# A change to a kernel

A Trainium2 kernel in raw Bass. Each change is traced through the code before it is run; then its result is given, and at the end why.

## The inputs

From the reference program:

~~~python
D_MODEL = 2048
BATCH = 1
SEQ = 1024
DEPTH = 1
D_MIX = D_MODEL
HEAD_DIM = 64
RWKV_WIDTH = D_MIX // 2
RWKV_HEADS = RWKV_WIDTH // HEAD_DIM
DECAY_LORA = 64
ICLR_LORA = 64
ATTN_WIDTH = D_MIX - RWKV_WIDTH
ATTN_Q_HEADS = ATTN_WIDTH // HEAD_DIM
GQA_GROUP = 8
ATTN_KV_HEADS = ATTN_Q_HEADS // GQA_GROUP
KV_WIDTH = ATTN_KV_HEADS * HEAD_DIM
WINDOW = 128
BLOCK = 128
RMS_EPS = 1e-5
LNX_EPS = 64e-5
NEG_INF = -1e30
RWKV_COLS = 4 * RWKV_WIDTH + DECAY_LORA + ICLR_LORA
ATTN_COLS = 2 * ATTN_WIDTH + 2 * KV_WIDTH
IN_COLS = RWKV_COLS + ATTN_COLS
kernel_name = "hymba_rwkv7_swa_sink_alibi_block"
_drawn_inputs = setup_inputs
def setup_inputs(seed: int = 0) -> dict:
    key = jax.random.key(seed)
    ks = jax.random.split(key, 20)
    f32 = jnp.float32
    L = DEPTH
    x = jax.random.normal(ks[0], (BATCH, SEQ, D_MODEL), f32)
    norm_gain = 1.0 + 0.05 * jax.random.normal(ks[1], (L, D_MODEL), f32)
    w_in = jax.random.normal(ks[2], (L, D_MODEL, IN_COLS), f32) * D_MODEL ** -0.5
    mu_rwkv = jax.random.uniform(ks[3], (L, RWKV_COLS), f32)
    w0 = jax.random.uniform(ks[4], (L, RWKV_WIDTH), f32, minval=-4.0, maxval=1.0)
    w_up = jax.random.normal(ks[5], (L, DECAY_LORA, RWKV_WIDTH), f32) * 0.5 * DECAY_LORA ** -0.5
    a0 = 0.5 * jax.random.normal(ks[6], (L, RWKV_WIDTH), f32)
    a_up = jax.random.normal(ks[7], (L, ICLR_LORA, RWKV_WIDTH), f32) * 0.5 * ICLR_LORA ** -0.5
    k_k = 0.85 + 0.05 * jax.random.normal(ks[8], (L, RWKV_WIDTH), f32)
    k_a = 1.0 + 0.05 * jax.random.normal(ks[9], (L, RWKV_WIDTH), f32)
    r_k = -0.04 + 0.02 * jax.random.normal(ks[10], (L, RWKV_HEADS, HEAD_DIM), f32)
    lnx_gain = 1.0 + 0.05 * jax.random.normal(ks[11], (L, RWKV_WIDTH), f32)
    lnx_bias = 0.01 * jax.random.normal(ks[12], (L, RWKV_WIDTH), f32)
    attn_sinks = 0.5 * jax.random.normal(ks[13], (L, ATTN_Q_HEADS), f32)
    w_out = jax.random.normal(ks[14], (L, D_MIX, D_MODEL), f32) * D_MIX ** -0.5
    final_gain = 1.0 + 0.05 * jax.random.normal(ks[15], (D_MODEL,), f32)
    return {"x": x, "norm_gain": norm_gain, "w_in": w_in, "mu_rwkv": mu_rwkv, "w0": w0,
            "w_up": w_up, "a0": a0, "a_up": a_up, "k_k": k_k, "k_a": k_a, "r_k": r_k,
            "lnx_gain": lnx_gain, "lnx_bias": lnx_bias, "attn_sinks": attn_sinks,
            "w_out": w_out, "final_gain": final_gain}
def setup_inputs(seed=0):
    import zlib
    import numpy as np
    out = dict(_drawn_inputs(seed))
    spreads = {}
    factors = {'w_up': 4.345,
     'k_k': 32.098,
     'k_a': 3.496,
     'r_k': 4.218,
     'lnx_gain': 3.563,
     'lnx_bias': 26.272,
     'attn_sinks': 6.888}
    for name, (base, spread) in spreads.items():
        noise = np.random.default_rng([zlib.crc32(name.encode()), seed]).standard_normal(out[name].shape)
        drawn = base * np.exp(spread * noise) if base else spread * noise
        out[name] = __import__('jax').numpy.asarray(drawn.astype(out[name].dtype))
    for name, factor in factors.items():
        out[name] = (out[name] * factor).astype(out[name].dtype)
    return out
~~~

## The kernel

This version passes the check below. Parts that the changes do not touch are left out, as marked.

~~~python
import math
from contextlib import ExitStack
import concourse.bass as bass
import numpy as np
from concourse import mybir
from concourse.bass import ds
F32 = mybir.dt.float32
F32R = mybir.dt.float32r
U8 = mybir.dt.uint8
ALU = mybir.AluOpType
ACT = mybir.ActivationFunctionType
AX = mybir.AxisListType.X
P = 128
T = 1024
D = 2048
KC = D // P
HD = 64
# ... lines 18 to 26 left out
BT = 128
NB = T // BT
NC_ = T // C
SUB = 16
HALF = T // 2
# ... lines 32 to 46 left out
def constants():
# ... lines 48 to 53 left out
    s, u = r % C, np.arange(C)[None, :]
    t["amask"] = np.concatenate([s <= u, s < u, s < u, s <= u], axis=1)
    for m in (16, 32):
        t[f"m{m}"] = (r // (2 * m) == c // (2 * m)) & (r % (2 * m) >= m) & (c % (2 * m) < m)
    key = np.arange(2 * BT)[None, :]
    d = BT + r - key
    t["dist"] = np.where((d >= 0) & (d < BT), d, 1e33)
    t["head_of"] = (r // HD == np.arange(2)[None, :])
    return np.concatenate([t[n].astype(np.float32) for n in CONSTS], axis=1)
def after(n, per, k):
    return n * per + k
def stage_a(nc, io, scr, pc_all, consts):
# ... lines 66 to 73 stand in the diff
        w_hi = [sb(f"w_hi{i}", [P, KH * P], F32R) for i in range(2)]
        w_lo = [sb(f"w_lo{i}", [P, KH * P], F32R) for i in range(2)]
        rms = sb("rms", [P, T])
        keep = sb("keep", [P, T], U8)
        lora = sb("lora", [P, T])
        raw = sb("raw", [P, T + 1])
        r = sb("r", [P, T])
        k = sb("k", [P, T])
        v = sb("v", [P, T])
        g = sb("g", [P, T])
        s1 = sb("s1", [P, T])
        s2 = sb("s2", [P, T])
# ... lines 86 to 92 left out
        inv2 = sb("inv2", [P, 2 * NB])
        eps = sb("eps", [P, 1])
        cst = consts
# ... lines 96 to 98 left out
        psum = ctx.enter_context(nc.psum_tensor("psum_a", [P, 8, HALF], F32))
# ... lines 100 to 144 left out
        with nc.Block() as block:
            @block.sync
            def _(sp):
                def load_half(t, half, first):
                    if not first:
                        if half == 0:
                            sp.wait_ge(w_ready[1], t)
                        else:
                            sp.wait_ge(w_ready[0], t + 1)
                    elif half == 1:
                        sp.wait_ge(w_ready[0], 1)
                    sp.dma_start(w_raw[:], io["w_in"][ds(t, 1), half].rearrange("a p n -> (a p) n")
                                 ).then_inc(w_landed, 16)
                sp.dma_start(par1[:], io["par1"]).then_inc(par_landed, 16)
                sp.dma_start(cst[:], io["consts"]).then_inc(par_landed, 16)
                sp.dma_start(par[:], io["par"]).then_inc(par_landed, 16)
                load_half(0, 0, True)
                for c in range(KC):
                    if c == 2:
                        load_half(0, 1, True)
                    if c >= 4:
                        sp.wait_ge(x_ready, c - 3)
                        sp.wait_ge(x_squared, c - 3)
                    sp.dma_start(x_in[c % 4][:], io["x_t"][c]).then_inc(x_landed[c % 4], 16)
                with sp.Fori(1, TILES) as t:
# ... lines 170 to 172 left out
            def _(pool):
                def store(n, name, src):
                    pool.wait_ge(made[name], after(n, 1, 1))
                    pool.sem_inc(stores_begun, 1)
                    if name in ("K", "B", "R", "KK"):
                        dst = scr["KB" if name in ("K", "B") else "QR"]
                        dst = dst[:, :, ds(n, 1)].rearrange("b p j s t -> p (b j) s t")
                        src = src[:].rearrange("p (b s t) -> p b s t", b=NB, s=2)
                        dst = dst[:, :, 0:4:3, :] if name in ("K", "R") else dst[:, :, 1:3, :]
                    else:
                        dst = scr[name][:, :, ds(n, 1)].rearrange("b p j t -> p (b j) t")
                        src = src.rearrange("p (b t) -> p b t", b=NB)
                    if name in ("K", "R"):
                        for c in range(2):
                            pool.dma_start(dst[:, :, c], src[:, :, c]).then_inc(stored[name], 16)
                    else:
                        if name in ("KK", "B"):
                            dst = dst.rearrange("p b s t -> p b (s t)")
                            src = src.rearrange("p b s t -> p b (s t)")
                        pool.dma_start(dst, src).then_inc(stored[name], 16)
                def pair(n, first):
# ... lines 194 to 196 left out
                    pool.dma_start(lora_up[:], io["lora_up"][ds(n, 1)].rearrange("a p n -> (a p) n")
# ... lines 198 to 208 left out
                for i in range(2):
                    pool.wait_ge(kv_made, i + 1)
                    pool.dma_start(scr["KVA"][i], raw[:, 1:T + 1]).then_inc(kv_stored, 16)
# ... lines 212 to 219 left out
            def _(act):
                def high_half(t, half, first=False):
                    act.wait_ge(w_landed, 32 * t + 16 * (half + 1))
                    if not first:
                        act.wait_ge(w_used[half], t)
                    nc.scalar.activation(w_hi[half][:], w_raw[:], ACT.Copy).then_inc(w_high[half], 1)
                def p(n, name):
                    return par[:, ds(n, 1), PAR.index(name)]
                act.wait_ge(par_landed, 48)
                high_half(0, 0, True)
                for c in range(KC):
                    if c == 2:
                        high_half(0, 1, True)
# ... lines 233 to 236 left out
                    nc.scalar.activation(x_hi[:, c], x_in[c % 4][:], ACT.Copy,
                                         scale=par1[:, c:c + 1]).then_inc(x_high, 1)
                high_half(1, 0)
                high_half(1, 1)
# ... lines 241 to 244 left out
                high_half(2, 0)
                high_half(2, 1)
                def pair(n, first):
                    t = TP * n + PRO
                    high_half(t, 0)
                    high_half(t, 1)
# ... lines 251 to 260 left out
                    high_half(t + 1, 0)
# ... lines 262 to 265 left out
                    high_half(t + 1, 1)
                    high_half(t + 2, 0)
                    high_half(t + 2, 1)
# ... lines 269 to 271 left out
                    for i in (3, 4):
                        high_half(t + i, 0)
                        high_half(t + i, 1)
# ... lines 275 to 277 left out
                    high_half(t + 5, 0)
                    high_half(t + 5, 1)
# ... lines 280 to 285 left out
            def _(dve):
# ... lines 287 to 291 left out
                def low_half(t, half):
                    dve.wait_ge(w_high[half], t + 1)
                    nc.vector.tensor_tensor(w_lo[half][:], w_raw[:], w_hi[half][:].bitcast(F32),
                                            ALU.subtract).then_inc(w_ready[half], 1)
                def p(n, name):
                    return par[:, ds(n, 1), PAR.index(name)]
                def read_tile(t, dst, scale=None):
                    dve.wait_ge(tile_done, t + 1)
                    src = banks(2 * _parity(t))
                    if scale is None:
                        ins = nc.vector.tensor_tensor(dst, src, rms[:], ALU.mult)
                    else:
                        ins = nc.vector.scalar_tensor_tensor(dst, src, scale, rms[:], ALU.mult, ALU.mult)
# ... lines 305 to 312 left out
                def shift(dst, mu):
                    then(nc.vector.tensor_tensor(dst, raw[:, 0:T], raw[:, 1:T + 1], ALU.subtract))
# ... lines 315 to 321 left out
                low_half(0, 0)
                dve.wait_ge(par_landed, 48)
                for c in range(KC):
                    if c == 2:
                        low_half(0, 1)
                    dve.wait_ge(x_high, c + 1)
                    nc.vector.scalar_tensor_tensor(x_lo[:, c], x_in[c % 4][:], par1[:, c:c + 1],
                                                   x_hi[:, c].bitcast(F32), ALU.mult, ALU.subtract
# ... lines 330 to 337 left out
                low_half(1, 0)
                low_half(1, 1)
# ... lines 340 to 343 left out
                low_half(2, 0)
                low_half(2, 1)
# ... lines 346 to 348 left out
                def pair(n, first):
                    t = TP * n + PRO
                    low_half(t, 0)
                    low_half(t, 1)
# ... lines 353 to 370 left out
                    low_half(t + 1, 0)
                    low_half(t + 1, 1)
# ... lines 373 to 377 left out
                    low_half(t + 2, 0)
                    low_half(t + 2, 1)
# ... lines 380 to 386 left out
                    nc.vector.tensor_copy(pc_all[:, ds(n, 1)].rearrange("p a c -> p (a c)"),
# ... lines 388 to 392 left out
                    then(nc.vector.tensor_scalar(a[:], a[:], 1.0, p(n, "k_a"), ALU.subtract, ALU.mult))
# ... lines 394 to 396 left out
                    low_half(t + 3, 0)
# ... lines 398 to 403 left out
                    low_half(t + 3, 1)
# ... lines 405 to 410 left out
                    then(nc.vector.tensor_scalar(inv2[:], psum[:, 4, 0:2 * NB], 1e-24, None, ALU.max))
                    then(nc.vector.reciprocal(inv2[:], inv2[:]))
                    spread = grow[:].rearrange("p (b d) -> p b d", d=HD)
                    then(nc.vector.tensor_copy(spread, inv2[:].unsqueeze(2).broadcast_to([P, 2 * NB, HD])))
                    dve.sem_inc(inv_ready, 1)
                    low_half(t + 4, 0)
                    low_half(t + 4, 1)
# ... lines 418 to 422 left out
                    low_half(t + 5, 0)
# ... lines 424 to 440 left out
                    low_half(t + 5, 1)
# ... lines 442 to 460 left out
            def _(pe):
                def project(t, parity, pace=False, reuse=True):
                    if reuse:
                        pe.wait_ge(tile_read, t - 1)
                    for half in range(2):
                        pe.wait_ge(w_ready[half], t + 1)
                        for kk in range(KH):
# ... lines 468 to 470 left out
                            cols = slice(kk * P, (kk + 1) * P)
                            for wt, xt in ((w_hi, x_hi), (w_hi, x_lo), (w_lo, x_hi)):
                                for h in range(2):
                                    mm = nc.tensor.matmul(
                                        psum[:, 2 * parity + h], wt[half][:, cols],
                                        xt[:, c, h * HALF:(h + 1) * HALF],
# ... lines 477 to 481 left out
                def const(name):
                    return cst[:, slice(*CONSTS[name])]
                project(0, 0, pace=True, reuse=False)
                pe.wait_ge(x_summed, KC)
                for h in range(2):
                    mm = nc.tensor.matmul(psum[:, 4 + h], const("mean"), acc[:, h * HALF:(h + 1) * HALF],
# ... lines 488 to 491 left out
                def pair(n, first):
# ... lines 493 to 500 left out
                    for i in range(2):
                        rows = slice(i * LORA, (i + 1) * LORA)
                        for h in range(2):
                            mm = nc.tensor.matmul(psum[:, 4 + 2 * i + h], lora_up[rows, :],
                                                  lora[rows, h * HALF:(h + 1) * HALF],
# ... lines 506 to 512 left out
                    for b_ in range(NB):
# ... lines 514 to 518 left out
                    for b_ in range(NB):
                        mm = nc.tensor.matmul(banks(4)[:, b_ * P:(b_ + 1) * P],
                                              grow[:, b_ * P:(b_ + 1) * P], const("ident"),
                                              start=True, stop=True)
                    mm.then_inc(norm_done, 1)
                    pe.wait_ge(rkr_ready, after(n, 1, 1))
                    pe.wait_ge(sigma_a, after(n, 1, 1))
                    for h in range(2):
                        mm = nc.tensor.matmul(psum[:, 6 + h], const("same_head"),
                                              s1[:, h * HALF:(h + 1) * HALF], start=True, stop=True)
                    mm.then_inc(bonus_done, 1)
                    project(t + 4, 1)
                    project(t + 5, 0)
# ... lines 532 to 537 stand in the diff
            return ctx.enter_context(nc.sbuf_tensor("b_" + name, shape, dt))
        def sem(name):
            return ctx.enter_context(nc.semaphore("b_" + name))
        kb = sb("kb", [P, PAIRS, 4 * C])
        qr = sb("qr", [P, PAIRS, 4 * C])
        qr_s = sb("qr_s", [P, PAIRS, 4 * C])
        vt = sb("vt", [P, PAIRS, BT])
        gs = sb("gs", [P, PAIRS, BT])
        bs = sb("bs", [P, PAIRS, BT])
        q = sb("q", [P, PAIRS, BT])
        sa = sb("sa", [P, PAIRS, BT])
        kw = sb("kw", [P, 2, 2 * BT])
        vw = sb("vw", [P, 2 * BT])
# ... lines 551 to 571 left out
        score = [sb(f"score{i}", [P, 4, 2 * BT]) for i in range(2)]
# ... lines 573 to 579 left out
        psum = ctx.enter_context(nc.psum_tensor("psum_b", [P, 8, HALF], F32))
        SCORE, PRODUCT, TURNED_P, U, F, ZY = (0, 1), (2, 3), (2, 3), 4, 5, (6, 7)
# ... lines 582 to 613 left out
        def const(name):
            return cst[:, slice(*CONSTS[name])]
        def many(ap, n):
            return ap.unsqueeze(1).broadcast_to([P, n, ap.shape[1]])
        def sides(c):
            u = C if c == 0 else 0
            return slice(u, u + C), slice(C - u, 2 * C - u)
# ... lines 621 to 625 left out
        def inversion_order():
            order = [("Y", 0), ("Y", 1)]
            for g in range(GROUPS):
                order += [("D", g), ("DT", g)]
                if g + 2 < GROUPS:
                    order.append(("Y", g + 2))
            order += [("Y2", 0), ("Y2", 1)]
            for g in range(GROUPS):
                order.append(("DT2", g))
                if g + 2 < GROUPS:
                    order.append(("Y2", g + 2))
# ... lines 637 to 646 left out
        with nc.Block() as block:
            def rounds(engine, round_, count=None):
                round_(0, 0, True, False)
                base = count[0] + count[1] if count else 0
                with engine.Fori(0, NB // 2 - 1) as m:
# ... lines 652 to 657 left out
                if count:
                    count[0], count[1] = base + (NB - 2) * count[2], 0
                round_(NB - 1, 1, False, True)
            @block.sync
            def _(sp):
                def load(n, name, dst, src):
                    sp.dma_start(dst, src).then_inc(landed[name], 16)
                def need(semaphore, value):
                    sp.wait_ge(semaphore, value)
                    sp.sem_inc(apart, 1)
                def whole(name, n):
                    return scr[name][ds(n, 1)].rearrange("a p j t -> (a p) j t")
                def whole4(name, n):
                    return scr[name][ds(n, 1)].rearrange("a p j s t -> (a p) j (s t)")
# ... lines 672 to 675 left out
                def load_attention(n, first=False):
                    load(n, "q", q[:], whole("Q", n))
                    if first:
                        window, cols = slice(0, BT), slice(BT, 2 * BT)
                    else:
                        window, cols = ds((n - 1) * BT, 2 * BT), slice(0, 2 * BT)
                    for i in range(2):
                        load(n, "kw", kw[i * HD:(i + 1) * HD, :, cols],
                             scr["KVA"][0, :, window].rearrange("(h d) t -> d h t", h=2))
                    load(n, "vw", vw[:, cols], scr["KVA"][1, :, window])
                def blocks_out(n, parity, first=False):
# ... lines 687 to 689 left out
                    for i in range(P // SUB):
                        rows = slice(i * SUB, (i + 1) * SUB)
                        sp.dma_start(scr["L"][i].rearrange("h s t -> s h t"),
# ... lines 693 to 696 left out
                    sp.dma_start(sub_l[:], scr["L"].rearrange("i h s t -> (i h) s t")).then_inc(l_in, 16)
                def blocks_back(n, first=False):
                    need(sub_done, after(n, 1, 1))
                    sp.dma_start(scr["X"].rearrange("i h a s t -> (i h) a s t"), sub_x[:]).then_inc(x_out, 16)
# ... lines 701 to 706 left out
                    for i in range(P // SUB):
                        rows = slice(i * SUB, (i + 1) * SUB)
                        sp.dma_start(x16[rows, :, :, i * SUB:(i + 1) * SUB].rearrange("s h a t -> s (h a) t"),
                                     scr["X"][i].rearrange("h a s t -> s (h a) t")).then_inc(x_in, 16)
# ... lines 711 to 729 left out
                sp.dma_start(sinks[:], io["sinks"]).then_inc(sinks_landed, 16)
# ... lines 731 to 735 left out
                rounds(sp, round_)
            @block.gpsimd
            def _(pool):
# ... lines 739 to 743 left out
                def inverses(n, first=False):
# ... lines 745 to 749 left out
                    for s in range(SUB - 1):
# ... lines 751 to 756 left out
                        then(nc.gpsimd.tensor_tensor(rows, rows, t, ALU.subtract))
# ... lines 758 to 768 left out
                def round_(n, parity, first, last):
# ... lines 770 to 778 left out
                    for c in range(2):
# ... lines 780 to 785 left out
                        pc = pc_all[:, :, ds(2 * n + c, 1)]
                        for i in range(2):
                            half = slice(i * HD, (i + 1) * HD)
                            then(nc.gpsimd.tensor_tensor(state_d[half], state[half, :, i],
                                                         pc[half].broadcast_to([HD, PAIRS, HD]), ALU.mult))
                        pool.sem_inc(decayed, 1)
                    if not last:
                        inverses(n + 1)
                then(nc.gpsimd.memset(sub_ident[:], 0.0))
                then(nc.gpsimd.affine_select(sub_ident[:], sub_ident[:], pattern=[[1, SUB], [-1, SUB]],
                                             compare_op=ALU.not_equal, fill=1.0, base=0,
                                             channel_multiplier=0))
                then(nc.gpsimd.memset(sub_x[:], 0.0))
                then(nc.gpsimd.memset(state[:], 0.0))
                then(nc.gpsimd.memset(x16[:], 0.0))
                pool.sem_inc(inited, 1)
                inverses(0, True)
                rounds(pool, round_, count)
                head_norm(NB)
            @block.scalar
            def _(act):
                def copy(dst, src, scale=1.0):
                    return nc.scalar.activation(dst, src, ACT.Copy, scale=scale)
                def exponentials(n, first, i):
                    lo = BT if first else 0
                    act.wait_ge(negmax, after(n, 4, i + 1))
                    for hh in range(4):
                        at = 4 * i + hh
                        s = score[i % 2][:, hh, lo:]
                        nc.scalar.activation(s, s, ACT.Exp, bias=top[:, 1, at:at + 1],
                                             accum_out=top[:, 2, at:at + 1])
                    heads = slice(4 * i, 4 * i + 4)
                    nc.scalar.activation(top[:, 3, heads], part[:, heads], ACT.Exp).then_inc(p_ready, 1)
                def turned_p(n, first, i):
# ... lines 820 to 823 left out
                def mix_out(n, group):
                    return scr["MIX"][ds(n, 1), :, group * PAIRS:(group + 1) * PAIRS].rearrange(
# ... lines 826 to 841 left out
                def rows_out(n, c):
                    _, vs = sides(c)
                    for i in range(2):
                        act.wait_ge(y_full, after(n, 4, 2 * c + i + 1))
                        src = psum[vs, ZY[i]].rearrange("p (h d) -> p h d", d=HD)
                        copy(y[vs, 8 * i:8 * i + 8], src).then_inc(y_read, 1)
# ... lines 848 to 886 left out
                squares(NB)
                roots(NB)
                act.wait_ge(mix_ready, NB)
                act.dma_start(mix_out(NB - 1, 0), mix[:]).then_inc(mix_stored, 16)
                act.wait_ge(mix_stored, 16 * (NB + 1))
                act.wait_ge(mixa_stored, 16 * NB)
            @block.vector
            def _(dve):
# ... lines 895 to 912 left out
                def gated(n):
# ... lines 914 to 916 left out
                    for i in range(2):
                        dve.wait_ge(yt_full, after(n - 1, 2, i + 1))
                        js = slice(4 * i, 4 * i + 4)
                        then(nc.vector.tensor_tensor(mix[:, js], psum[:, 4 + i].rearrange("p (j t) -> p j t", t=BT),
# ... lines 921 to 924 left out
                def softmax_scores(n, first, i):
                    lo = BT if first else 0
                    w = 2 * BT - lo
                    for par_ in range(2):
                        dve.wait_ge(s_full, after(n, 8, 2 * i + par_ + 1))
                        for jj in range(2):
                            hh = 2 * par_ + jj
                            slope = 2.0 ** (-8.0 * (quad_head(i, hh) + 1) / HEADS)
                            src = psum[:, SCORE[par_], jj * w:(jj + 1) * w]
                            ins = nc.vector.scalar_tensor_tensor(
                                score[i % 2][:, hh, lo:], const("dist")[:, lo:], -slope, src,
# ... lines 936 to 938 left out
                    heads = slice(4 * i, 4 * i + 4)
                    then(nc.vector.tensor_reduce(top[:, 0, heads], score[i % 2][:, :, lo:], AX, ALU.max))
                    then(nc.vector.scalar_tensor_tensor(top[:, 1, heads], top[:, 0, heads], -1.0,
                                                        neg_sinks[:, heads], ALU.mult, ALU.min))
                    then(nc.vector.tensor_tensor(part[:, heads], top[:, 1, heads], neg_sinks[:, heads],
                                                 ALU.subtract))
                    dve.sem_inc(negmax, 1)
                def outputs(n, i):
                    heads = slice(4 * i, 4 * i + 4)
# ... lines 948 to 966 left out
                def level(n, i):
                    kind, g = ORDER[i]
                    hs = slice(4 * g, 4 * g + 4)
                    dve.wait_ge(lev_full, after(n, LEV, i + 1))
                    src = psum[:, lev_bank(i)].rearrange("p (h t) -> p h t", t=P)
                    if kind in ("Y", "Y2"):
                        mask = const("m16" if kind == "Y" else "m32")
                        ins = nc.vector.tensor_tensor(ym[:, hs], src, many(mask, 4), ALU.mult)
                    elif kind == "D":
                        ins = nc.vector.tensor_tensor(x32[:, hs], x16[:, hs, 0], src, ALU.subtract)
                    elif kind == "DT":
                        ins = nc.vector.tensor_tensor(xt[:, hs], x16[:, hs, 1], src, ALU.subtract)
                    else:
                        ins = nc.vector.tensor_tensor(xt[:, hs], xt[:, hs], src, ALU.subtract)
# ... lines 981 to 989 left out
                def new_state(n, c):
                    pc = pc_all[:, :, ds(2 * n + c, 1)]
# ... lines 992 to 996 left out
                    for i in range(2):
                        half = slice(i * HD, (i + 1) * HD)
# ... lines 999 to 1001 left out
                def round_(n, parity, first, last):
# ... lines 1003 to 1036 left out
                    for i in range(2):
                        js = slice(4 * i, 4 * i + 4)
                        dve.wait_ge(ot_full, after(n, 2, i + 1))
                        then(nc.vector.tensor_tensor(mix_a[:, js], psum[:, ZY[i]].rearrange("p (j t) -> p j t", t=BT),
# ... lines 1041 to 1051 left out
                mean(NB)
                variance(NB)
                deviation(NB)
                gated(NB)
            @block.tensor
            def _(pe):
                ident = const("ident")
                def turn(dst, src):
                    return nc.tensor.transpose(dst, src, ident)
# ... lines 1061 to 1075 left out
                def scores(n, first, i):
                    lo = BT if first else 0
                    w = 2 * BT - lo
                    if i >= 1:
                        pe.wait_ge(s_read, after(n, 4, i))
                    for par_ in range(2):
                        rows = slice(par_ * HD, (par_ + 1) * HD)
                        for jj in range(2):
                            j = 2 * i + jj
                            mm = nc.tensor.matmul(psum[:, SCORE[par_], jj * w:(jj + 1) * w], q[rows, j],
                                                  kw[rows, j // 4, lo:], start=True, stop=True)
                        mm.then_inc(s_full, 1)
                def turn_p(n, first, i, m):
# ... lines 1089 to 1092 left out
                    for hh in (2 * m, 2 * m + 1):
                        for wnd in ((1,) if first else (0, 1)):
                            mm = turn(psum[:, TURNED_P[m], at:at + P], score[i % 2][:, hh, wnd * BT:(wnd + 1) * BT])
# ... lines 1096 to 1112 left out
                def products(n, g):
# ... lines 1114 to 1119 left out
                    for jj in range(2):
                        j = 2 * g + jj
                        for c in range(2):
                            for par_ in range(2):
                                rows = slice(par_ * HD, (par_ + 1) * HD)
# ... lines 1125 to 1157 left out
                def z(n, c, am):
                    us, _ = sides(c)
                    cols = slice(c * P, (c + 1) * P)
# ... lines 1161 to 1189 left out
                def f(n, c):
                    if c == 1:
                        pe.wait_ge(o_read, after(n, 4, 2))
                    for i in range(2):
                        pe.wait_ge(u_read, after(n, 4, 2 * c + i + 1))
                        for hh in range(8):
                            h = 8 * i + hh
                            half = slice((h % 2) * HD, (h % 2 + 1) * HD)
# ... lines 1198 to 1210 left out
                def round_(n, parity, first, last):
# ... lines 1212 to 1229 left out
                    if not first:
                        turn(psum[:, TURNED_P[0], 0:P], vw[:, 0:BT])
                    turn(psum[:, TURNED_P[0], P:2 * P], vw[:, BT:]).then_inc(va_full, 1)
# ... lines 1233 to 1284 left out
                                      o[:, 2 * j:2 * j + 2].rearrange("p h d -> p (h d)"))
                        mm.then_inc(ot_full, 1)
                pe.wait_ge(inited, 2)
                for g in range(GROUPS):
                    products(0, g)
                rounds(pe, round_)
                pe.wait_ge(u_read, 4 * NB)
                pe.wait_ge(state_read, 2 * NB)
                turn_y(NB)
def stage_c(nc, io, scr, cst):
    with ExitStack() as ctx:
        def sb(name, shape, dt=F32):
# ... lines 1297 to 1303 stand in the diff
        w_hi = [sb(f"w_hi{i}", [P, KH * P], F32R) for i in range(2)]
        w_lo = [sb(f"w_lo{i}", [P, KH * P], F32R) for i in range(2)]
        x_in = sb("x_in", [P, HALF])
        xn = sb("xn", [P, KC, HALF])
        sq = sb("sq", [P, HALF])
        acc = sb("acc", [P, HALF])
        rms = sb("rms", [P, HALF])
        gain = sb("gain", [P, KC])
# ... lines 1312 to 1318 stand in the diff
        w_high = [sem(f"w_high{i}") for i in range(2)]
        w_ready = [sem(f"w_ready{i}") for i in range(2)]
        w_used = [sem(f"w_used{i}") for i in range(2)]
        x_landed = sem("x_landed")
        tile_done, tile_read = sem("tile_done"), sem("tile_read")
        squared, summed, gained = sem("squared"), sem("summed"), sem("gained")
        mean_done, rooted, rms_ready = sem("mean_done"), sem("rooted"), sem("rms_ready")
        scaled_pool, scaled_dve = sem("scaled_pool"), sem("scaled_dve")
        out_stored = [sem(f"out_stored{i}") for i in range(4)]
        inited = sem("inited")
        BY_DVE = (4, 10)
        GROUP = 2
        LAST = 2 * KC - 1
        with nc.Block() as block:
            @block.sync
            def _(sp):
                def load_half(s, t, half, first=False):
                    if not first:
                        sp.wait_ge(w_ready[half], s)
                    sp.dma_start(w_raw[half][:], io["w_out"][ds(t, 1), half].rearrange("a p n -> (a p) n")
                                 ).then_inc(w_landed[half], 16)
                def load_x(s, t, h, first=False):
                    if not first:
                        sp.wait_ge(tile_read, s)
# ... lines 1343 to 1364 stand in the diff
                        for half in range(2):
                            load_half(KC, 0, half)
                        load_x(KC, 0, 1)
                        first = 1
                    else:
                        for half in range(2):
                            load_half(1, 1, half)
                        load_mix_2(0)
                        load_mix_2(1)
                        load_x(1, 1, 0)
                        first = 2
                    with sp.Fori(first, KC) as t:
# ... lines 1377 to 1381 left out
                for t in range(0, KC, GROUP):
                    if t < BY_DVE[1]:
                        sp.wait_ge(scaled_dve, BY_DVE[0] + t // GROUP + 1)
                    else:
                        sp.wait_ge(scaled_pool, KC - BY_DVE[0] + (t - BY_DVE[1]) // GROUP + 1)
                    sp.dma_start(io["out"][t:t + GROUP, :, HALF:].rearrange("k p n -> p k n"),
                                 xn[:, t:t + GROUP]).then_inc(out_stored[3], 16)
                sp.wait_ge(out_stored[3], 16 * KC // GROUP)
            @block.scalar
            def _(act):
                def high_half(s, half, first=False):
                    act.wait_ge(w_landed[half], 16 * (s + 1))
                    if not first:
# ... lines 1395 to 1405 stand in the diff
                    if not first:
                        act.wait_ge(summed, s)
                    tile = xn[:, ds(t, 1)].rearrange("p a t -> p (a t)")
                    nc.scalar.activation(sq[:], tile, ACT.Square).then_inc(squared, 1)
                    act.wait_ge(squared, s + 1)
                    nc.scalar.activation(tile, tile, ACT.Copy, scale=gain[:, ds(t, 1)]).then_inc(gained, 1)
                def root(h):
                    act.wait_ge(mean_done, h + 1)
                    nc.scalar.activation(rms[:], psum[:, 4], ACT.Sqrt, bias=eps[:, 0:1]).then_inc(rooted, 1)
# ... lines 1415 to 1423 stand in the diff
                        high_half(s, 0)
                        high_half(s, 1)
                        square(s - 1, KC - 1)
                        root(0)
                    high_half(s + 1, 0)
                    high_half(s + 1, 1)
                    if h == 0:
                        mix_high_2(0)
                        mix_high_2(1)
                    square(s, 0, first=(h == 0))
                    with act.Fori(2, KC) as t:
                        high_half(s + t, 0)
                        high_half(s + t, 1)
                        if h == 0:
                            mix_high_2(t)
                        square(s + t - 1, t - 1)
                square(LAST, KC - 1)
                root(1)
            @block.vector
            def _(dve):
                def low_half(s, half):
                    dve.wait_ge(w_high[half], s + 1)
                    nc.vector.tensor_tensor(w_lo[half][:], w_raw[half][:], w_hi[half][:].bitcast(F32),
# ... lines 1447 to 1458 stand in the diff
                    if h == 1:
                        which = min(t, 2) if isinstance(t, int) else 2
                        dve.wait_ge(out_stored[which], 16 * (1, 1, KC - 2)[which])
                    nc.vector.tensor_tensor(xn[:, ds(t, 1)].rearrange("p a t -> p (a t)"), psum[:, bank],
                                            x_in[:], ALU.add).then_inc(tile_read, 1)
                def invert(h):
                    dve.wait_ge(rooted, h + 1)
# ... lines 1466 to 1474 stand in the diff
                        low_half(s, 0)
                        low_half(s, 1)
                        add(s - 1, KC - 1, 1, 0)
                        invert(0)
                        dve.wait_ge(rms_ready, 1)
                        dve.wait_ge(gained, KC)
                        for t in range(BY_DVE[0]):
                            nc.vector.tensor_tensor(xn[:, t], xn[:, t], rms[:], ALU.mult).then_inc(scaled_dve, 1)
                    low_half(s + 1, 0)
                    low_half(s + 1, 1)
                    if h == 0:
                        mix_low_2(0)
                        mix_low_2(1)
                    add(s, 0, 0, h)
                    if h == 1:
                        low_half(s + 2, 0)
                        low_half(s + 2, 1)
                        add(s + 1, 1, 1, h)
                        low_half(s + 3, 0)
                        low_half(s + 3, 1)
                        add(s + 2, 2, 0, h)
                    with dve.Fori(1 + h, KC // 2) as m:
                        for i in range(2):
                            low_half(s + 2 * m + i, 0)
                            low_half(s + 2 * m + i, 1)
# ... lines 1500 to 1506 left out
                for t in range(0, BY_DVE[1], GROUP):
                    group = xn[:, t:t + GROUP]
                    nc.vector.tensor_tensor(group, group, rms[:].unsqueeze(1).broadcast_to([P, GROUP, HALF]),
                                            ALU.mult).then_inc(scaled_dve, 1)
            @block.gpsimd
            def _(pool):
# ... lines 1513 to 1520 left out
                def scale(t, n=1):
                    group = xn[:, t:t + n]
                    nc.gpsimd.tensor_tensor(group, group, rms[:].unsqueeze(1).broadcast_to([P, n, HALF]),
                                            ALU.mult).then_inc(scaled_pool, 1)
                def store(t):
# ... lines 1526 to 1529 left out
                    pool.dma_start(io["out"][t, :, 0:HALF], xn[:, t]).then_inc(out_stored[min(t, 2)], 16)
# ... lines 1531 to 1548 left out
                pool.wait_ge(gained, 2 * KC)
                for t in range(BY_DVE[1], KC, GROUP):
                    scale(t, GROUP)
                for i, n in enumerate((1, 1, KC - 2)):
                    pool.wait_ge(out_stored[i], 16 * n)
            @block.tensor
            def _(pe):
                def project(s, bank, h, pace=False, between=None):
                    if between is not None or not pace:
                        pe.wait_ge(tile_read, s - 1)
                    for half in range(2):
                        pe.wait_ge(w_ready[half], s + 1)
# ... lines 1561 to 1567 stand in the diff
                                                      start=(c == 0 and wt is w_hi and mt is m_hi),
                                                      stop=(c == KC - 1 and wt is w_lo))
                        mm.then_inc(w_used[half], 1)
                        if half == 0 and between is not None:
                            between()
                    pe.wait_ge(w_used[1], s + 1)
                    pe.sem_inc(tile_done, 1)
                def mean(h):
                    pe.wait_ge(summed, (h + 1) * KC)
                    nc.tensor.matmul(psum[:, 4], cst[:, slice(*CONSTS["mean"])], acc[:],
                                     start=True, stop=True).then_inc(mean_done, 1)
                for h in range(2):
# ... lines 1580 to 1586 stand in the diff
                        project(s + 1, 1, 1)
                    with pe.Fori(1, KC // 2) as m:
                        project(s + 2 * m, 0, h)
                        project(s + 2 * m + 1, 1, h)
                mean(1)
SCRATCH = {
    "KB": (NB, P, PAIRS, 4, C), "QR": (NB, P, PAIRS, 4, C),
    "V": (NB, P, PAIRS, BT), "GS": (NB, P, PAIRS, BT), "BS": (NB, P, PAIRS, BT),
    "Q": (NB, P, PAIRS, BT), "SA": (NB, P, PAIRS, BT),
    "KVA": (2, P, T), "MIX": (NB, P, KC, BT),
    "L": (P // SUB, HEADS, SUB, SUB), "X": (P // SUB, HEADS, 2, SUB, SUB),
}
# ... lines 1599 to 1620 left out
        "x_t": x_t,
        "w_in": tiles(a["w_in"][0], starts),
        "w_out": tiles(a["w_out"][0], range(0, D, P)),
        "par": par,
        "par1": np.concatenate([channels(a["norm_gain"][0], KC), mu[3 * RW:3 * RW + 2 * LORA, None]], axis=1),
        "final_gain": channels(a["final_gain"], KC),
        "sinks": np.broadcast_to(a["attn_sinks"][0, quads], (P, HEADS)),
        "lora_up": lora_up,
        "consts": constants(),
    }
    return {n: np.ascontiguousarray(v) for n, v in out.items()}
def program(nc, io, scr):
    with ExitStack() as ctx:
        pc_all = ctx.enter_context(nc.sbuf_tensor("pc_all", [P, PAIRS, NC_], F32))
        cst = ctx.enter_context(nc.sbuf_tensor("cst", [P, CONST_COLS], F32))
        stage_a(nc, io, scr, pc_all, cst)
        stage_b(nc, io, scr, pc_all, cst)
        stage_c(nc, io, scr, cst)
def kernel(**inputs):
    from concourse import bacc
    from concourse.bass_utils import run_bass_kernel_spmd
    nc = bacc.Bacc("TRN2", target_bir_lowering=False, num_devices=1)
    arrays = {f"in_{name}": a for name, a in layout(inputs).items()}
    io = {name: nc.dram_tensor(f"in_{name}", arrays[f"in_{name}"].shape, F32, kind="ExternalInput").ap()
          for name in (n[3:] for n in arrays)}
    scr = {name: nc.dram_tensor(f"scratch_{name}", shape, F32).ap() for name, shape in SCRATCH.items()}
    io["out"] = nc.dram_tensor("out", (KC, P, T), F32, kind="ExternalOutput").ap()
    program(nc, io, scr)
    r = run_bass_kernel_spmd(nc, [arrays], core_ids=[0])
    return np.ascontiguousarray(np.asarray(r.results[0]["out"]).reshape(D, T).T)[None]
~~~

## The check

Each version is built for the chip and then run in the instruction-level simulator with its race detector on. The run must end, and the outputs must be finite and agree with the reference within bounds. A version can fail by a data race, a semaphore race, a deadlock, NaN or inf, wrong values, a read of memory that it has not written, or a refusal by the build. The simulator fills memory that was never written with NaN and refuses most reads of bytes that still belong to an earlier tile. The race detector takes semaphore waits and drains, with what follows from them, as order. Queue order serves between TensorE's matmuls and transposes, except in the row-tile case below; on another engine it does not order a compute instruction's write after an earlier compute instruction's read, whatever the distance. It also counts as data races, when nothing orders them, two engines on one PSUM bank and 32-partition quadrant, reads included; two matmuls from different row tiles of one tiling mode into one bank and quadrant; and two Pool instructions in which different Q7 cores both read or both write the same 16 partitions, the cores being counted from each operand's start partition. A wait on an engine's compute instruction covers its earlier compute instructions. Most reads of SBUF or PSUM bytes last written under another tensor's name are refused, padding included.

## Change 1, to the kernel above

~~~diff
--- before.py
+++ after.py
@@ -66,8 +66,10 @@
     with ExitStack() as ctx:
         def sb(name, shape, dt=F32):
             return ctx.enter_context(nc.sbuf_tensor("a_" + name, shape, dt))
+        semaphores = []
         def sem(name):
-            return ctx.enter_context(nc.semaphore(name))
+            semaphores.append(nc.alloc_semaphore(name))
+            return semaphores[-1]
         x_hi = sb("x_hi", [P, KC, T], F32R)
         x_lo = sb("x_lo", [P, KC, T], F32R)
         w_raw = sb("w_raw", [P, KH * P])
@@ -532,6 +534,7 @@
                 pair(0, True)
                 with pe.Fori(1, PAIRS) as n:
                     pair(n, False)
+        nc.clear_and_free_semaphores(semaphores)
 def stage_b(nc, io, scr, pc_all, cst):
     with ExitStack() as ctx:
         def sb(name, shape, dt=F32):
@@ -1297,7 +1300,7 @@
             return ctx.enter_context(nc.sbuf_tensor("c_" + name, shape, dt))
         def sem(name):
             return ctx.enter_context(nc.semaphore("c_" + name))
-        m_in = [sb(f"m_in{i}", [P, HALF]) for i in range(4)]
+        m_in = sb("m_in", [P, HALF])
         m_hi = sb("m_hi", [P, 2, KC, HALF], F32R)
         m_lo = sb("m_lo", [P, 2, KC, HALF], F32R)
         w_raw = [sb(f"w_raw{i}", [P, KH * P]) for i in range(2)]
@@ -1312,7 +1315,7 @@
         eps = sb("eps", [P, 1])
         psum = ctx.enter_context(nc.psum_tensor("psum_c", [P, 8, HALF], F32))
         gain_landed = sem("gain_landed")
-        m_landed = [sem(f"m_landed{i}") for i in range(4)]
+        m_landed = [sem(f"m_landed{i}") for i in range(KC // 2)]
         m2_landed = sem("m2_landed")
         m_high, m_ready = sem("m_high"), sem("m_ready")
         w_landed = [sem(f"w_landed{i}") for i in range(2)]
@@ -1343,22 +1346,22 @@
                     sp.dma_start(x_in[:], io["x_t"][ds(t, 1), :, h * HALF:(h + 1) * HALF]
                                  .rearrange("a p n -> (a p) n")).then_inc(x_landed, 16)
                 def load_mix(i):
-                    if i >= 4:
-                        sp.wait_ge(m_ready, i - 3)
-                    src = scr["MIX"][0:NB // 2, :, i].rearrange("b p t -> p b t")
-                    sp.dma_start(m_in[i % 4][:].rearrange("p (b t) -> p b t", t=BT), src
-                                 ).then_inc(m_landed[i % 4], 16)
+                    for k in (2 * i, 2 * i + 1):
+                        src = scr["MIX"][0:NB // 2, :, k].rearrange("b p t -> p b t")
+                        sp.dma_start(xn[:, k].rearrange("p (b t) -> p b t", t=BT), src
+                                     ).then_inc(m_landed[i], 16)
                 sp.dma_start(gain[:], io["final_gain"]).then_inc(gain_landed, 16)
                 def load_mix_2(k):
-                    sp.wait_ge(m_ready, KC + k)
+                    if not isinstance(k, int) or k > 0:
+                        sp.wait_ge(m_ready, KC // 2 + k)
                     src = scr["MIX"][NB // 2:, :, ds(k, 1)].rearrange("b p c t -> p (b c) t")
-                    sp.dma_start(m_in[0][:].rearrange("p (b t) -> p b t", t=BT), src).then_inc(m2_landed, 16)
-                for i in range(4):
-                    load_mix(i)
+                    sp.dma_start(m_in[:].rearrange("p (b t) -> p b t", t=BT), src).then_inc(m2_landed, 16)
                 load_half(0, 0, 0, True)
-                for i in range(4, KC):
+                for i in range(3):
                     load_mix(i)
                 load_half(0, 0, 1, True)
+                for i in range(3, KC // 2):
+                    load_mix(i)
                 load_x(0, 0, 0, True)
                 for h in range(2):
                     if h == 1:
@@ -1395,11 +1398,12 @@
                         act.wait_ge(w_used[half], s)
                     nc.scalar.activation(w_hi[half][:], w_raw[half][:], ACT.Copy).then_inc(w_high[half], 1)
                 def mix_high(i):
-                    act.wait_ge(m_landed[i % 4], 16 * (i // 4 + 1))
-                    nc.scalar.activation(m_hi[:, 0, i], m_in[i % 4][:], ACT.Copy).then_inc(m_high, 1)
+                    act.wait_ge(m_landed[i], 32)
+                    two = slice(2 * i, 2 * i + 2)
+                    nc.scalar.activation(m_hi[:, 0, two], xn[:, two], ACT.Copy).then_inc(m_high, 1)
                 def mix_high_2(k):
                     act.wait_ge(m2_landed, 16 * (k + 1))
-                    nc.scalar.activation(m_hi[:, 1, ds(k, 1)].rearrange("p a t -> p (a t)"), m_in[0][:],
+                    nc.scalar.activation(m_hi[:, 1, ds(k, 1)].rearrange("p a t -> p (a t)"), m_in[:],
                                          ACT.Copy).then_inc(m_high, 1)
                 def square(s, t, first=False):
                     act.wait_ge(tile_read, s + 1)
@@ -1415,9 +1419,10 @@
                 act.wait_ge(inited, 1)
                 act.wait_ge(gain_landed, 16)
                 high_half(0, 0, True)
-                for i in range(KC):
+                for i in range(KC // 2):
+                    if i == 3:
+                        high_half(0, 1, True)
                     mix_high(i)
-                high_half(0, 1, True)
                 for h in range(2):
                     s = h * KC
                     if h == 1:
@@ -1447,12 +1452,13 @@
                                             ALU.subtract).then_inc(w_ready[half], 1)
                 def mix_low(i):
                     dve.wait_ge(m_high, i + 1)
-                    nc.vector.tensor_tensor(m_lo[:, 0, i], m_in[i % 4][:], m_hi[:, 0, i].bitcast(F32),
+                    two = slice(2 * i, 2 * i + 2)
+                    nc.vector.tensor_tensor(m_lo[:, 0, two], xn[:, two], m_hi[:, 0, two].bitcast(F32),
                                             ALU.subtract).then_inc(m_ready, 1)
                 def mix_low_2(k):
-                    dve.wait_ge(m_high, KC + k + 1)
+                    dve.wait_ge(m_high, KC // 2 + k + 1)
                     lo, hi = (m[:, 1, ds(k, 1)].rearrange("p a t -> p (a t)") for m in (m_lo, m_hi))
-                    nc.vector.tensor_tensor(lo, m_in[0][:], hi.bitcast(F32), ALU.subtract).then_inc(m_ready, 1)
+                    nc.vector.tensor_tensor(lo, m_in[:], hi.bitcast(F32), ALU.subtract).then_inc(m_ready, 1)
                 def add(s, t, bank, h):
                     dve.wait_ge(tile_done, s + 1)
                     dve.wait_ge(x_landed, 16 * (s + 1))
@@ -1466,9 +1472,10 @@
                     nc.vector.reciprocal(rms[:], rms[:]).then_inc(rms_ready, 1)
                 nc.vector.memset(eps[:], RMS_EPS).then_inc(inited, 1)
                 low_half(0, 0)
-                for i in range(KC):
+                for i in range(KC // 2):
+                    if i == 3:
+                        low_half(0, 1)
                     mix_low(i)
-                low_half(0, 1)
                 for h in range(2):
                     s = h * KC
                     if h == 1:
@@ -1561,7 +1568,7 @@
                         for kk in range(KH):
                             c = half * KH + kk
                             if pace:
-                                pe.wait_ge(m_ready, h * KC + c + 1)
+                                pe.wait_ge(m_ready, (c // 2 + 1) if h == 0 else KC // 2 + c + 1)
                             cols = slice(kk * P, (kk + 1) * P)
                             for wt, mt in ((w_hi, m_hi), (w_hi, m_lo), (w_lo, m_hi)):
                                 mm = nc.tensor.matmul(psum[:, bank], wt[half][:, cols], mt[:, h, c],
@@ -1580,7 +1587,6 @@
                     s = h * KC
                     if h == 0:
                         project(0, 0, 0, pace=True)
-                        pe.wait_ge(m_ready, KC)
                         project(1, 1, 0, pace=True)
                     else:
                         project(s, 0, 1, pace=True, between=lambda: mean(0))
~~~

### Trace

1. The diff, in order.
   - Stage A `sem`: names now come from `nc.alloc_semaphore` and are kept in `semaphores`.
   - Stage A tail: `nc.clear_and_free_semaphores(semaphores)` after the Block.
   - Stage C `m_in`: four `[P, HALF]` buffers become one.
   - `m_landed`: 4 semaphores become `KC // 2` = 8.
   - `load_mix(i)`: two DMAs into `xn[:, 2i]` and `xn[:, 2i+1]`, no wait.
   - `load_mix_2(k)`: target `m_in`; the wait is `KC // 2 + k`, and none for k = 0.
   - SP prologue: order w half 0, mix 0..2, w half 1, mix 3..7, x.
   - `mix_high`, `mix_low`: two columns of `m_hi`, `m_lo` at a time, source `xn`.
   - `mix_high_2`, `mix_low_2`: source `m_in`; in `mix_low_2` the threshold is `KC // 2 + k + 1`.
   - ACT and DVE prologues: 8 trips, with w half 1 at i == 3.
   - `project` pace: `c // 2 + 1` for h = 0, `KC // 2 + c + 1` for h = 1.
   - The lone `pe.wait_ge(m_ready, KC)` is removed.

2. Landing counts. `load_mix(3)` issues DMAs for k = 6 and 7, each `.then_inc(m_landed[3], 16)`. `mix_high(3)` has `act.wait_ge(m_landed[3], 32)`. Can partial completions of the two satisfy it? The Trainium skill's DMA page warns about two in-flight DMAs sharing a semaphore when the wait is for less than their full sum. Here 32 is the full sum and nothing else increments that name, so both have landed. Indices run 0..7 over 8 semaphores, and columns over 0..15. Closed.

3. Shapes. `xn` is `[P, KC, HALF]`, so `xn[:, k]` is `[128, 512]`, viewed as (b=4, t=128). The source `scr["MIX"][0:4, :, k]` viewed as p b t is `[128, 4, 128]`. They match. `m_hi[:, 0, two]` and `xn[:, two]` are both `[128, 2, 512]`. The ACT Copy writes F32R into SBUF, as before. The DVE subtract reads two SBUF inputs starting at partition 0, so no quadrant mismatch arises. Each operand lies in SBUF and is legal there.

4. Who writes and reads `xn` at the start? The DMAs fill all 16 columns. ACT reads a pair after the 32. DVE reads it after `dve.wait_ge(m_high, i + 1)`. The first overwrite is `add(0, 0, 0, 0)`, a DVE write to `xn[:, 0]`. Can it overtake an earlier read?
   - Against ACT: DVE passed `m_high` ≥ 8 in `mix_low(7)`, which covers all eight ACT reads.
   - Against DVE's own reads: queue order does not suffice. `add` waits `tile_done` ≥ 1. PE increments it after `project(0)`, which at c = 14 and 15 waited `m_ready` ≥ 8, the completion of `mix_low(7)` and the DVE instructions before it.
   - Against the DMA writes: they landed before the ACT reads.
   
   Of the later writers of column t, `square` in place waits `tile_read`, which follows `add`. The chain closes for every column, because `tile_done` ≥ 1 already implies all eight pairs are consumed.

5. PE pacing for h = 0. c = 0, 1 wait 1; c = 8 waits 5; c = 15 waits 8. `mix_low(c // 2)` wrote columns 2(c//2) and +1, which include c. The matching `m_hi` writes are ordered through DVE's wait on `m_high`. With the lone wait gone, `project(1, 1, 0, pace=True)` needs the same columns, and its waits top out at 8, already met. The old value KC would be the completion of 16 single-column increments; the new count is 8. The removal loses no order.

6. PE pacing for h = 1. c = 0 waits 9, c = 7 waits 16, c = 15 waits 24. DVE supplies 8 + 16 = 24 increments in total, and `mix_low_2(c)` is number 8 + c + 1. The thresholds match, and the last is reachable.

7. `m_in` reuse. Does k = 0, without a wait, overwrite anything live? `m_in` is now untouched by the first half, and no earlier access in stage C names it. k = 1 waits `m_ready` ≥ 9, the completion of `mix_low_2(0)`. That instruction waited `m_high` ≥ 8 + 0 + 1, so the ACT read is past as well. k = 8 waits 16, and k = 15 waits 23, each after `mix_low_2(k - 1)`. `m2_landed` then has only one DMA in flight per wait of `16 * (k + 1)`. For a Fori variable, `not isinstance(k, int)` keeps the wait. The Fori bodies at 1377 to 1381 are left out, but their thresholds depend only on k. Closed.

8. Can the prologue deadlock? SP queues w half 0, mix 0..2, w half 1, mix 3..7 and x with no wait among them. ACT runs `high_half(0,0)`, mix 0, 1, 2, `high_half(0,1)`, mix 3..7. DVE runs the same order against `w_high` and `m_high`. PE `project(0)` half 0 covers c = 0..7, needing `m_ready` 4, and `mix_low(3)` now follows `low_half(0, 1)`. Neither that nor the half-1 ACT work waits on PE, since `first=True` skips `w_used`. Next, `load_half(1, 1, 0)` waits `w_ready[0]` ≥ 1, which DVE gives at once. `high_half(1, 0)` waits `w_used[0]` ≥ 1, which needs only `m_ready` 4 and w half 0. `high_half(1, 1)` needs the end of `project(0)`, so `m_ready` 8, all queued earlier on both engines.

   SP stops at `load_mix_2(1)` for `m_ready` 9. DVE reaches it through `mix_low_2(0)` after `low_half(1, 1)`, whose loads are already issued. `load_x(1, 1, 0)` waits `tile_read` 1, from `add(0)` after `mix_low_2(1)`, whose load precedes it on SP. No cycle.

9. Space. Three 2 KiB buffers per partition go away and nothing is added, so SBUF in stage C shrinks. Stage C gains four semaphores.

10. Stage A's clear. The old form entered each semaphore in the ExitStack; the new one clears and frees the list after `with nc.Block()` has closed and before `stage_b` allocates. Could an engine of stage A still wait on one of these? The call is outside the Block, after every engine's stage A program. Could stage B increment a reused number before the clear runs? The printed lines show no explicit barrier between the call and stage B's Block, whose SP begins with DMA increments. Whether the call orders the other engines, and whether freed numbers go first to stage B, is builder behaviour the code does not show; the Trainium skill does not say. The names persist only in stage A code, so no later wait refers to a freed one. This remains an open risk, with no line that turns it into a fault.

11. Weighing. The data path closes at every access. Its riskiest new access is the DVE `add` overwriting `xn[:, 0]` after it served as staging; `pe.wait_ge(m_ready, (c // 2 + 1) if h == 0 ...)`, reaching 8 before `tile_done`, closes it. The counts 8 and 24 agree on SP, ACT, DVE and PE. The only residue is the ordering of stage A's clear against stage B's first increments, which would show as a semaphore race. The forecast is a pass, with that reservation.

Verdict before the run: it passes the check (chance of passing: 66 in 100).

### Result

The version failed with a semaphore race.

~~~text
SemaphoreRace: SP (I-2707) increments semaphore 100:b_landed_kb from 0 to 16 but is not ordered after Pool (I-2703), which cleared it: on hardware the increment may land before that and be discarded.
~~~

## Trying a fix

Step 10 of the trace found this: Pool's I-2703 is the clear, and SP's I-2707 raises 100:b_landed_kb from 0 to 16 in stage B. No line orders SP after the clear. A barrier of all engines right after it does, for every reused number.

~~~diff
--- before.py
+++ after.py
@@ -536,4 +536,5 @@
                     pair(n, False)
         nc.clear_and_free_semaphores(semaphores)
+        nc.all_engine_barrier()
 def stage_b(nc, io, scr, pc_all, cst):
     with ExitStack() as ctx:
~~~

Every engine now meets Pool after the clear and before its first instruction of stage B, so neither SP's DMA increments nor another engine's can precede it. The barrier sits outside the Block and outside any loop, so each engine reaches it once and no count changes. What remains is whether the builder offers this call under this name, and whether stage C, which may not have been reached, hides a second fault. The counts 8 and 24 there agree. Chance of passing: 85 in 100.

The patched version passed the check.

The run confirms that a barrier right after the clear closes the race, and that stage C, with its counts 8 and 24, passes too; the patched version was not run on a chip. The patch cures the fault and keeps all of change 1. Its price is that no engine enters stage B until every engine has reached the barrier, Pool after its clear. No printed line of stage B or C makes another such call.

## Why change 1 failed

The rule is that clearing a semaphore is one engine's write to a hardware number, and another engine's later increment of that number must be ordered after it. It comes from the message; the Trainium skill's architecture overview agrees that engines run in parallel and synchronize only through semaphores.

Before the change, stage A's semaphores were entered with `ctx.enter_context(nc.semaphore(name))`, and no printed line issued a clear between the stages. How that form releases its numbers is not printed; that version passed.

By the message, the fault can occur on hardware. A discarded increment would leave the wait for that load short, probably a hang (not run).

The trace in hindsight. Step 10 found the place and asked the right question, then left it open. Its remark that the call is "outside the Block, after every engine's stage A program" speaks to stage A's waits only. Text position gives no order between the call and other engines' later code. The step noted that no barrier was printed, yet it closed with "no line that turns it into a fault", and step 11 kept the matter as a reservation and forecast a pass.

Step 10 also reasoned about the wrong object with "The names persist only in stage A code, so no later wait refers to a freed one". Clearing acts on a hardware number. A free followed at once by the `"b_" + name` allocations invites reuse. That the numbers really were reused, and that Pool does the clearing, came only with the message.

The counts of steps 2, 5, 6, 7 and 9 hold: 32 per `m_landed`, `m_ready` 8 then 24, thresholds 9, 16 and 23 for `m_in`, and three 2 KiB buffers saved. The patched version keeps all of that stage C code.

To carry over. When a change clears and frees semaphores between two phases, find what orders every engine's first increment of a reused number after the clear. If nothing does, treat it as a fault rather than a reservation.
